# A change to a kernel

A Trainium2 kernel in Tile. Each change is traced through the code before it is run; then its result is given, and at the end why.

## The inputs

From the reference program:

~~~python
D_MODEL = 1024
BATCH = 1
SEQ = 2048
DEPTH = 2
DEC_BATCH = 8
DEC_SEQ = 8
PAST_LEN = 16384
PAGE_SIZE = 128
N_MIXERS = 2
N_A_LAYERS = (DEPTH + N_MIXERS - 1) // N_MIXERS
N_B_LAYERS = DEPTH // N_MIXERS
N_MEM = 256
X_WIDTH = D_MODEL // 4
X_HEADS = 4
X_HEAD_DIM = X_WIDTH // X_HEADS
GDN_WIDTH = 3 * D_MODEL // 4
GDN_DK = 128
GDN_DV = 128
GDN_HEADS = GDN_WIDTH // GDN_DV
QKV_WIDTH = GDN_HEADS * (2 * GDN_DK + GDN_DV)
GDN_CONV = 4
GDN_CHUNK = 64
SC_WIDTH = 3 * D_MODEL // 4
SC_CONV = 3
BRANCH_WIDTH = GDN_WIDTH + X_WIDTH
COLS_A = QKV_WIDTH + 2 * GDN_HEADS + BRANCH_WIDTH + X_WIDTH
COLS_B = 3 * SC_WIDTH + BRANCH_WIDTH + X_WIDTH
EPS = 1e-6
kernel_name = 'hybrid_gdn_shortconv_memxattn_step'
_drawn_inputs = setup_inputs
def setup_inputs(seed: int = 0) -> dict:
    key = jax.random.key(seed)
    ks = jax.random.split(key, 24)
    def nrm(k, shape, scale):
        return jax.random.normal(k, shape, jnp.float32) * scale
    dt = jnp.exp(jax.random.uniform(ks[11], (N_A_LAYERS, GDN_HEADS), jnp.float32,
                                    np.log(1e-3), np.log(1e-1)))
    return {
        'x_prompt': nrm(ks[0], (BATCH, SEQ, D_MODEL), 1.0),
        'x_sample': nrm(ks[1], (DEC_BATCH, DEC_SEQ, D_MODEL), 1.0),
        'mem_prompt': nrm(ks[2], (BATCH, N_MEM, D_MODEL), 1.0),
        'state_gdn': nrm(ks[3], (N_A_LAYERS, DEC_BATCH, GDN_HEADS, GDN_DK, GDN_DV), 0.05),
        'state_gdn_conv': nrm(ks[4], (N_A_LAYERS, DEC_BATCH, GDN_CONV - 1, QKV_WIDTH), 1.0),
        'state_sconv': nrm(ks[5], (N_B_LAYERS, DEC_BATCH, SC_CONV - 1, SC_WIDTH), 1.0),
        'cache_mem_k': nrm(ks[6], (DEPTH, DEC_BATCH, N_MEM, X_HEADS, X_HEAD_DIM), 1.0),
        'cache_mem_v': nrm(ks[7], (DEPTH, DEC_BATCH, N_MEM, X_HEADS, X_HEAD_DIM), 1.0),
        'norm_g': 1.0 + nrm(ks[8], (DEPTH, D_MODEL), 0.02),
        'w_in_a': nrm(ks[9], (N_A_LAYERS, D_MODEL, COLS_A), D_MODEL ** -0.5),
        'conv_w_a': nrm(ks[10], (N_A_LAYERS, GDN_CONV, QKV_WIDTH), GDN_CONV ** -0.5),
        'a_log': jnp.log(jax.random.uniform(ks[12], (N_A_LAYERS, GDN_HEADS), jnp.float32, 1.0, 16.0)),
        'dt_bias': dt + jnp.log(-jnp.expm1(-dt)),
        'o_norm_g': 1.0 + nrm(ks[13], (N_A_LAYERS, GDN_DV), 0.02),
        'w_in_b': nrm(ks[14], (N_B_LAYERS, D_MODEL, COLS_B), D_MODEL ** -0.5),
        'conv_w_b': nrm(ks[15], (N_B_LAYERS, SC_CONV, SC_WIDTH), SC_CONV ** -0.5),
        'mem_norm_g': 1.0 + nrm(ks[16], (D_MODEL,), 0.02),
        'w_mem_kv': nrm(ks[17], (DEPTH, D_MODEL, 2 * X_WIDTH), D_MODEL ** -0.5),
        'w_out': nrm(ks[18], (DEPTH, BRANCH_WIDTH, D_MODEL), BRANCH_WIDTH ** -0.5),
        'final_norm_g': 1.0 + nrm(ks[19], (D_MODEL,), 0.02),
    }
def setup_inputs(seed=0):
    import zlib
    import numpy as np
    out = dict(_drawn_inputs(seed))
    spreads = {}
    factors = {'o_norm_g': 3.9, 'mem_norm_g': 8.116, 'final_norm_g': 8.02, 'cache_mem_k': 3.434}
    for name, (base, spread) in spreads.items():
        noise = np.random.default_rng([zlib.crc32(name.encode()), seed]).standard_normal(out[name].shape)
        drawn = base * np.exp(spread * noise) if base else spread * noise
        out[name] = __import__('jax').numpy.asarray(drawn.astype(out[name].dtype))
    for name, factor in factors.items():
        out[name] = (out[name] * factor).astype(out[name].dtype)
    return out
~~~

## The kernel

This version passes the check below. Parts that the changes do not touch are left out, as marked.

~~~python
from contextlib import ExitStack, contextmanager
import numpy as np
import concourse.bass as bass
import concourse.tile as tile
from concourse import bass_isa, mybir
from concourse._compat import with_exitstack
from concourse.masks import make_identity
F16 = mybir.dt.float16
F32 = mybir.dt.float32
F32R = mybir.dt.float32r
I32 = mybir.dt.int32
AF = mybir.ActivationFunctionType
# ... lines 13 to 16 left out
P = 128
D = 1024
KB = 8
NT = 4
TOK = 512
NS = 64
SB = 8
HEADS = 6
NMEM = 256
NCHK = 16
EPS = 1e-6
TARGET = 13
HOP = 250.0
EXTRA = 50.0
HOPS = {("PE", "DVE"): 200.0, ("PE", "ACT"): 200.0, ("ACT", "PE"): 230.0, ("DVE", "PE"): 210.0, ("DVE", "ACT"): 150.0,
        ("DVE", "POOL"): 170.0, ("ACT", "POOL"): 170.0, ("ACT", "DVE"): 150.0, ("POOL", "DVE"): 60.0, ("POOL", "PE"): 100.0,
# ... lines 33 to 38 stand in the diff
NSTR = 2
W_FIRST = 0
W_LOW, W_HIGH, W_AHEAD = 4, 0, 3
ATT_A, MEM_A = 5, 3
ATT_B, MEM_B = 5, 3
class Flag:
    def __init__(self):
        self.on = False
        self.t = 0.0
    def ok(self):
        return self.on
class Credit:
    def __init__(self, fl, n):
        self.fl = fl
        self.n = n
        self.t = 0.0
    def get(self, k=1):
        while self.n < k or self.t > self.fl.cur.t:
            yield Need(self, k)
        self.n -= k
    def put(self, k=1, after=0.0):
        self.n += k
        self.t = self.fl.cur.t + after
class Need:
    def __init__(self, credit, k):
        self.credit, self.k = credit, k
# ... lines 65 to 69 left out
class Job:
    def __init__(self, prio, gen, t, seq, name):
        self.prio, self.gen, self.t, self.seq, self.name = prio, gen, t, seq, name
        self.eng = None
        self.ready = t
        self.on = None
def where(g):
    while g.gi_yieldfrom is not None and hasattr(g.gi_yieldfrom, "gi_frame"):
        w = g.gi_frame.f_lineno
        g = g.gi_yieldfrom
    return f"{w}>{g.gi_frame.f_lineno}"
class Flow:
    def __init__(self):
        self.clk = {"PE": 0.0, "DVE": 0.0, "ACT": 0.0, "POOL": 0.0, "DMA": 0.0}
        self.jobs = []
        self.seq = 0
        self.cur = Job(0, None, 0.0, 0, "top")
    def op(self, eng, cost):
        j = self.cur
        t = j.t if j.eng in (None, eng) else j.t + HOPS[j.eng, eng] + EXTRA
        start = max(self.clk[eng], t)
        self.clk[eng] = j.t = start + cost
        j.eng = eng
    @contextmanager
    def aside(self):
        j = self.cur
        t, e = j.t, j.eng
        yield
        j.t, j.eng = t, e
    def urge(self, name, prio):
        for j in self.jobs:
# ... lines 101 to 103 left out
    def spawn(self, prio, gen, name=""):
        self.seq += 1
        done = Flag()
        j = Job(prio, self._wrap(gen, done), self.cur.t, self.seq, name)
        self.jobs.append(j)
        self.jobs.sort(key=lambda x: (x.prio, x.seq))
        return done
    def _wrap(self, gen, done):
        yield from gen
        self.set(done)
    def set(self, flag, after=0.0):
        flag.on = True
        flag.t = self.cur.t + after
    def run(self):
        while self.jobs:
            now = self.clk["PE"]
            best, nxt = None, None
            for j in self.jobs:
                if j.on is not None:
                    if not j.on.ok():
                        continue
                    j.ready = max(j.ready, j.on.t + (HOP if isinstance(j.on, Flag) else 0.0))
                    j.on = None
                r = j.ready
                if j.prio >= 4 and j.prio < 9:
                    r = max(r, self.clk["DVE"] - 800.0, self.clk["ACT"] - 800.0, self.clk["POOL"] - 800.0)
# ... lines 130 to 132 left out
                nxt = r if nxt is None else min(nxt, r)
            if best is None:
                assert nxt is not None, "stuck: " + ", ".join(f"{j.name}:{where(j.gen)}" for j in self.jobs)
                self.clk["PE"] = nxt
# ... lines 137 to 139 left out
            best.eng = None
# ... lines 141 to 147 left out
            else:
                best.ready = best.t + (HOP if best.eng is not None else 0.0)
# ... lines 150 to 157 left out
class Eng:
    def __init__(self, fl, name, eng, in_psum):
        self._a = (fl, name, eng, in_psum)
    def __getattr__(self, fn):
        fl, name, eng, in_psum = self._a
        f = getattr(eng, fn)
        def cost(out, args, kw):
            n = count(out)
            aps = [out] + [x for x in args if is_ap(x)]
            if name == "ACT":
                own = sum(1 for k in ("scale", "bias", "accum_out") if is_ap(kw.get(k)))
# ... lines 169 to 181 left out
            if fn == "tensor_tensor":
                h = sum(1 for x in aps if x.dtype == F16)
                return 150.0 + (2.1, 1.88, 1.88, 1.66)[h] * n
            return 120.0 + {"tensor_copy": 3.3, "affine_select": 2.3, "tensor_scalar": 3.5}.get(fn, 1.0) * n
        def call(out, *args, **kw):
            fl.op(name, cost(out, args, kw))
# ... lines 188 to 196 left out
):
# ... lines 198 to 201 left out
    sp = ctx.enter_context(tc.tile_pool(name="sp", bufs=2))
    gp = ctx.enter_context(tc.tile_pool(name="gp", bufs=2))
    tp = ctx.enter_context(tc.tile_pool(name="tp", bufs=2))
# ... lines 205 to 207 left out
    ctx.enter_context(tc.manual_schedule(engines={ET.PE, ET.DVE, ET.Activation, ET.Pool, ET.SP}))
    fl = Flow()
# ... lines 210 to 212 left out
    V = Eng(fl, "DVE", nc.vector, in_psum)
    A = Eng(fl, "ACT", nc.scalar, in_psum)
    G = Eng(fl, "POOL", nc.gpsimd, in_psum)
    def mm(out, lhsT, rhs, start=True, stop=True):
# ... lines 217 to 219 left out
        fl.op("PE", 3.0 + (max(n, 64) / 2.4 if rhs.dtype == F16 else max(n, 128) / 0.6))
        nc.tensor.matmul(out, lhsT=lhsT, rhs=rhs, start=start, stop=stop)
    def tr(out, in_, ident):
        fl.op("PE", 109.0)
        nc.tensor.transpose(out, in_, ident)
    def dma(out, in_):
# ... lines 226 to 229 left out
        fl.clk["DMA"] = max(fl.clk["DMA"], t) + n / 300.0
        nc.sync.dma_start(out, in_)
        return fl.clk["DMA"] + 2000.0
    def until(t):
        return max(0.0, t - fl.cur.t)
    def wait(*flags):
# ... lines 236 to 242 stand in the diff
    wrawc = Credit(fl, 2)
    whlc = Credit(fl, NW)
    ppc = Credit(fl, 2)
    gc_ = Credit(fl, 4)
# ... lines 247 to 257 stand in the diff
    def const(shape, dt, name):
        return cp.tile(shape, dt, tag=name, name=name)
    def bc(ap, shape):
        return ap.to_broadcast(shape)
    def col(ap, n):
        return ap.rearrange("p (o f) -> p o f", o=1).to_broadcast([ap.shape[0], n, ap.shape[1]])
# ... lines 264 to 267 left out
    def pbank():
        return psum("pp", [P, TOK], 2, "psp")
# ... lines 270 to 273 left out
    def piece(name, w=TOK):
        return sp.tile([P, w], F32, tag="pc", name=name, bufs=NPC)
    def tmp(name, w=TOK):
        return sp.tile([P, w], F32, tag="tmp", name=name, bufs=NTMP)
    def k1(name, dt=F32):
        return gp.tile([P, 2, P], dt, tag="k1", name=name, bufs=NK1)
    def k2(name, dt=F32):
        return gp.tile([P, 4, P], dt, tag="k2", name=name, bufs=NK2)
    def kq16(name):
        return gp.tile([P, 2, P], F16, tag="kq", name=name, bufs=NKQ)
    def kh(name, bufs=2):
        return gp.tile([P, P], F32, tag=name, name=name, bufs=bufs)
    def big(name):
        return bigp.tile([P, 2, KB, TOK], F16, tag="big", name=name)
    def tiny(tag, n=4, bufs=3):
        return tp.tile([P, n], F32, tag=tag, name=tag, bufs=bufs)
    def hs_tile(name):
        return sp.tile([P, 2, KB, NS], F16, tag="hs", name=name, bufs=1)
# ... lines 292 to 305 left out
    def pow2(am, n, sc_out, inv_out):
        m = tp.tile([P, n], F32, tag="p2m", name="p2m")
        V.tensor_scalar(m, am, 1e-30, None, op0=ALU.max)
        b = tp.tile([P, n], F32, tag="p2b", name="p2b")
        V.tensor_scalar(b.bitcast(I32), m.bitcast(I32), 0x7F800000, None, op0=ALU.bitwise_and)
        V.tensor_scalar(inv_out.bitcast(I32), b.bitcast(I32), -(TARGET << 23), None, op0=ALU.add)
        V.tensor_scalar(sc_out.bitcast(I32), inv_out.bitcast(I32), -1, 254 << 23, op0=ALU.mult, op1=ALU.add)
    def absmax_all(src_col, n, name):
        am = tp.tile([P, n], F32, tag="am", name=name)
        G.partition_all_reduce(am, src_col, P, bass_isa.ReduceOp.absmax)
        return am
    def gain_scale(g, name):
        mx = tp.tile([P, 1], F32, tag="gmx", name="gmx")
        V.tensor_reduce(mx, g, axis=AX.X, op=ALU.max, apply_absolute_value=True)
        V.tensor_scalar(mx, mx, 32.0, None, op0=ALU.mult)
        am = absmax_all(mx, 1, "gam")
        sc = const([P, 1], F32, name + "_s")
        inv = const([P, 1], F32, name + "_i")
        pow2(am, 1, sc, inv)
        gs = const([P, KB], F32, name + "_g")
        V.tensor_scalar(gs, g, sc, None, op0=ALU.mult)
        return gs, inv
# ... lines 328 to 330 left out
    class W:
        def __init__(self, ap, inv_h, ncols=P):
            self.ap, self.inv_h, self.ncols = ap, inv_h, ncols
            self.ready = Flag()
        def free(self):
            whlc.put()
    def prep(w, raw):
        n = w.ncols
        mx = tp.tile([P, 1], F32, tag="wmx", name="wmx")
        V.tensor_reduce(mx, raw, axis=AX.XY, op=ALU.max, apply_absolute_value=True)
        yield
        am = absmax_all(mx, 1, "wam")
        sc = tp.tile([P, 1], F32, tag="wsc", name="wsc")
        w.inv = tp.tile([P, 1], F32, tag="winv", name="winv", bufs=9)
        yield
        pow2(am, 1, sc, w.inv)
        if w.inv_h is not None:
            w.isc = tp.tile([P, 1], F32, tag="wisc", name="wisc", bufs=9)
# ... lines 349 to 368 left out
    class Mem:
        def __init__(self, u):
            self.u = u
            self.ncols = P
            self.ap = mem_d[:, :, u * P:(u + 1) * P]
            self.ready = Flag()
        def free(self):
            whlc.put()
# ... lines 377 to 387 left out
    def use(w):
        asked[0] = max(asked[0], w.at + 1)
        fl.urge("weights", urgency())
        yield from wait(w.ready)
    def weights(ws):
# ... lines 393 to 402 left out
        for i, w in enumerate(ws):
# ... lines 404 to 407 left out
            if isinstance(w, Mem):
                yield from wait(fl.spawn(2, mem_norm(w, raw), "mem"))
# ... lines 410 to 417 left out
    WA = [[W(wa_d[i], inv0) for i in gr] for gr in groupsA]
    WB = [[W(wb_d[i], inv1) for i in gr] for gr in groupsB]
    WO = [[W(wo_d[l, k], None) for k in range(KB)] for l in range(2)]
# ... lines 421 to 424 left out
    for l, (Wl, att, at) in enumerate(((WA, ATT_A, MEM_A), (WB, ATT_B, MEM_B))):
# ... lines 426 to 435 left out
    def proj(ps, w, H, every=1):
        for k in range(KB):
            mm(ps, w.t[:, 0, k], H[:, 0, k], start=k == 0, stop=False)
            mm(ps, w.t[:, 0, k], H[:, 1, k], start=False, stop=False)
            mm(ps, w.t[:, 1, k], H[:, 0, k], start=False, stop=k == KB - 1)
            if k % every == every - 1 and k < KB - 1:
                yield 0
# ... lines 443 to 486 left out
    def norm_split(X, flags, N, gs, get_H, summer=None, free=None, tm=None):
# ... lines 488 to 490 left out
        H = yield from get_H()
# ... lines 492 to 504 left out
        yield from wait(*[fl.spawn(fl.cur.prio, strand(i), "norm") for i in range(NSTR)])
        gc_.put()
    H = [None] * (NT + 1)
    Hf = [Flag() for _ in range(NT + 1)]
# ... lines 509 to 537 left out
    def xs_norm():
        yield from wait(Hf[XS_AFTER])
# ... lines 540 to 548 left out
        H[NT] = hs_cur[0]
# ... lines 550 to 554 left out
    def kv_proj(l):
# ... lines 556 to 580 left out
        v_ = tmp("vf").rearrange("p (z f) -> p z f", z=2)
# ... lines 582 to 627 left out
    def make_masks():
# ... lines 629 to 631 left out
        V.tensor_scalar(identK, ident, MS, None, op0=ALU.mult)
# ... lines 633 to 642 left out
        prev = ident
        for li in range(6):
# ... lines 645 to 653 left out
            prev = cur
# ... lines 655 to 661 left out
    cwa = const([P, 18, 4], F32, "cwa")
    cwb = const([P, 6, 3], F32, "cwb")
    og = const([P, 1], F32, "og")
# ... lines 665 to 673 left out
        V.tensor_scalar(cwa, cwa, 0.5, None, op0=ALU.mult)
# ... lines 675 to 684 left out
    tab_ok = [Flag() for _ in range(NT + 1)]
    ea = const([P, HEADS], F32, "ea")
    def tables(t, small_done):
# ... lines 688 to 691 left out
        yield from wait(Hf[t])
# ... lines 693 to 726 left out
        V.tensor_tensor(za, za, z, op=ALU.min)
# ... lines 728 to 732 left out
        V.tensor_scalar(e1, e1, 1.0, None, op0=ALU.add)
        V.reciprocal(bt, e1)
        u1 = tmpt("u1")
        V.tensor_scalar(u1, y1, 1.0, None, op0=ALU.add)
# ... lines 737 to 743 left out
        V.tensor_tensor(l1, l1, um, op=ALU.mult)
        V.tensor_scalar(u1, u1, 1.0, None, op0=ALU.is_equal)
        V.tensor_tensor(l1, l1, u1, op=ALU.add)
        V.tensor_tensor(l1, l1, y1, op=ALU.mult)
        V.tensor_scalar(z, z, 0.0, None, op0=ALU.max)
        V.tensor_tensor(l1, l1, z, op=ALU.add)
        V.tensor_tensor(gt, l1, col(ea, n_c), op=ALU.mult)
# ... lines 751 to 755 left out
        if sample:
            G.memset(Gc, 0.0)
            G.memset(Gt, 0.0)
            gm8 = tp.tile([NS, HEADS, SB], F32, tag="gm8", name="gm8", bufs=1)
            for h in range(HEADS):
                V.tensor_scalar(gm8[:, h], bsel, g[:NS, 0, h:h + 1], None, op0=ALU.mult)
        yield
        yield from gc_.get()
        ps = gbank("psG")
        if sample:
            mm(ps[:NS, 2, 0:6], triU8, g[:NS, 0])
            mm(ps[:NS, 2, 8:14], bd8[:NS, :NS], g[:NS, 0])
            mm(ps[:, 3, :HEADS * SB], ones[:NS, :], gm8.rearrange("p h b -> p (h b)"))
# ... lines 769 to 775 left out
        else:
            V.tensor_copy(Gc[:NS, 0], ps[:NS, 2, 0:6])
            V.tensor_copy(Gt[:NS, 0], ps[:NS, 2, 8:14])
            A.activation(eGls.rearrange("p h b -> p (h b)"), ps[:, 3, :HEADS * SB], AF.Exp)
# ... lines 780 to 782 left out
        V.tensor_tensor(Gt, Gt, Gc, op=ALU.subtract)
# ... lines 784 to 786 left out
        x1c.put(2)
    br_sp = [dp.tile([NT, KB, P, TOK], F32, tag=f"br{l}", name=f"br_sp{l}") for l in range(2)]
    brs_sp = [dp.tile([P, KB, NS], F32, tag=f"brs{l}", name=f"brs_sp{l}") for l in range(2)]
    x1_sp = dp.tile([NT, P, KB, TOK], F32, tag="x1", name="x1_sp")
    x1s_sp = dp.tile([P, KB, NS], F32, tag="x1s", name="x1s_sp")
    mxbr = [const([P, NT + 1, KB], F32, f"mxbr{l}") for l in range(2)]
    br_ok = [[[Flag() for _ in range(KB)] for _ in range(NT + 1)] for _ in range(2)]
    wgsc = Credit(fl, 4)
    def finish_br(l, t, blk, br):
        V.tensor_reduce(mxbr[l][:, t, blk:blk + 1], br, axis=AX.X, op=ALU.max, apply_absolute_value=True)
        dma(br_sp[l][t, blk] if t < NT else brs_sp[l][:, blk], br)
        fl.set(br_ok[l][t][blk], 2500.0)
        (pc if t < NT else wgsc).put(1, 2500.0)
    def half_isc(w):
        hi = tp.tile([P, 1], F32, tag="hisc", name="hisc", bufs=4)
        V.tensor_scalar(hi, w.isc, 0.5, None, op0=ALU.mult)
        return hi
    def gate_evac(ps, hisc, wg, N):
        A.activation(wg, ps[:, :N], AF.Tanh, scale=hisc)
        yield
        V.scalar_tensor_tensor(wg, wg, 1.0, ps[:, :N], op0=ALU.add, op1=ALU.mult)
        ppc.put()
    def gate(w, hisc, Ht, N):
        if N == TOK:
            yield from pc.get()
            wg = piece("wg")
        else:
            yield from wgsc.get()
            wg = sp.tile([P, N], F32, tag="wgs", name="wgs", bufs=4)
        yield from use(w)
        yield from ppc.get()
        ps = pbank()
        yield from proj(ps[:, :N], w, Ht)
        done = fl.spawn(0, gate_evac(ps, hisc, wg, N), "gate")
        return wg, done
    def evac(ps, dst):
        A.activation(dst[:, 0], ps, AF.Copy, scale=2.0 ** -QK)
        yield
        V.scalar_tensor_tensor(dst[:, 1], ps, 2.0 ** -QK, dst[:, 0], op0=ALU.mult, op1=ALU.subtract)
        ppc.put()
        yield 0
    def attn_chunk(l, c, xq, sa, ov, wgs, need, last, t):
        yield from wait(*need)
        cs = slice(c * P, (c + 1) * P)
        sm = tiny("asm")
        yield from gc_.get(2)
        psa = [gbank("psc").rearrange("p (z c) f -> p z (c f)", z=2) for _ in range(2)]
        for p in range(2):
            for a in range(2):
                r = slice(64 * a, 64 * a + 64)
                kv = KV[l][0]
                mm(psa[a][:, p], xq[p][r, 0, cs], kv[r, 0, p], start=True, stop=False)
# ... lines 839 to 845 stand in the diff
            V.scalar_tensor_tensor(mx, mx, -1.0, sa, op0=ALU.mult, op1=ALU.mult)
            mxs.append(mx)
        yield from Sc.get()
        bank = sbank("po")
        po = bank[:, 0:2].rearrange("p c (h f) -> p (c h) f", h=2)
        px = bank[:, 2:4]
        for a in range(2):
            yield from Mc.get(2)
            pe = [half("ape") for _ in range(2)]
            for p in range(2):
                A.activation(pe[p], psa[a][:, p], AF.Exp, scale=sa[:, p:p + 1], bias=mxs[a][:, p:p + 1],
# ... lines 857 to 864 left out
            Mc.put(2)
            yield
            yield from Mc.get(2)
            ph, pl = [gp.tile([P, 4, P], F16, tag="k1", name="apT", bufs=NK1) for _ in range(2)]
# ... lines 869 to 873 left out
            for p in range(2):
                hd = 2 * p + a
                ds = slice(hd * 64, hd * 64 + 64)
                for m in range(2):
                    vv = KV[l][1][:, :, m, ds]
                    mm(po[:, hd], ph[:, 2 * p + m], vv[:, 0], start=m == 0, stop=False)
                    mm(po[:, hd], ph[:, 2 * p + m], vv[:, 1], start=False, stop=False)
                    mm(po[:, hd], pl[:, 2 * p + m], vv[:, 0], start=False, stop=m == 1)
            Mc.put(2)
        rs = tiny("ars", bufs=2)
# ... lines 884 to 892 left out
        yield
        for p in range(2):
            V.scalar_tensor_tensor(wgs[p][:, cs], px[:, p], ov[:, p:p + 1], wgs[p][:, cs], op0=ALU.mult, op1=ALU.mult)
        Sc.put()
        if last:
# ... lines 898 to 904 stand in the diff
        yield from o4c.get()
        yield from gc_.get()
        sT = k2("sT").rearrange("p (z c) f -> p z (c f)", z=2)
        psT = gbank("psT").rearrange("p c f -> p (c f)").rearrange("p (m b q f) -> p m b q f", m=2, b=SB, q=2)
        for q in range(4):
# ... lines 910 to 931 left out
        mx = tiny("smx", 2, bufs=2)
        V.tensor_reduce(mx, pR.rearrange("p (z m) f -> p z (m f)", z=2), axis=AX.X, op=ALU.max)
        V.tensor_scalar(mx, mx, -0.125, None, op0=ALU.mult)
        sm = tiny("ssm", 2, bufs=2)
# ... lines 936 to 987 left out
    def attn_group(l, ws, Hs, Hfs, kv_done):
        for w in ws[2:]:
            yield from use(w)
        with fl.aside():
            hscs = [half_isc(ws[2]), half_isc(ws[3])]
        sa, ov = [const([P, 2], F32, f"{nm}{l}") for nm in ("sa", "ov")]
        def scales():
            yield from wait(kv_done)
            for p in range(2):
                yield from wait(ws[p].ready)
                V.scalar_tensor_tensor(sa[:, p:p + 1], ws[p].isc, 0.125 * 4.0 ** QK, kisc[l][:, p:p + 1], op0=ALU.mult, op1=ALU.mult)
                V.tensor_tensor(ov[:, p:p + 1], hscs[p], visc[l][:, p:p + 1], op=ALU.mult)
        scaled = fl.spawn(2, scales(), "scales")
        chunks = []
        for t in range(NT):
            yield from wait(Hfs[t])
            xq, need = [], [scaled]
            for p in range(2):
                yield from pc.get()
                xq.append(sp.tile([P, 2, TOK], F16, tag="pc", name="xq", bufs=NPC))
                yield from ppc.get()
                ps = pbank()
                yield from proj(ps, ws[p], Hs[t])
                need.append(fl.spawn(3, evac(ps, xq[p]), "xq"))
            wgs = []
            for p in range(2):
                wg, d = yield from gate(ws[2 + p], hscs[p], Hs[t], TOK)
# ... lines 1015 to 1021 stand in the diff
                bigc.put()
        yield from wait(Hfs[NT])
        yield from xoc.get()
        xbd = k1("xbd").rearrange("p z f -> p (z f)").rearrange("p (b q f) -> p b q f", b=SB, q=2)
        with fl.aside():
            G.memset(xbd, 0.0)
        need = [kv_done] + chunks[-1:]
        for p in range(2):
            yield from ppc.get()
            ps = pbank()
            yield from proj(ps[:, :NS], ws[p], Hs[NT])
            def ev(ps=ps, p=p):
                pv = ps[:, :NS].rearrange("p (b s) -> p b s", s=8)
                for a in range(2):
                    r = slice(64 * a, 64 * a + 64)
                    A.activation(xbd[r, :, p, 8 * a:8 * a + 8], pv[r], AF.Copy, scale=ws[p].isc[r])
                ppc.put()
                yield 0
            need.append(fl.spawn(3, ev(), "xbd"))
        wgs = []
        for p in range(2):
            wg, d = yield from gate(ws[2 + p], hscs[p], Hs[NT], NS)
            wgs.append(wg)
            need.append(d)
        for w in ws:
            w.free()
        return fl.spawn(2, attn_sample(l, xbd, wgs, hscs, need), "attn_s")
    gcp = const([P, 18, 3], F32, "gcp")
    def conv_silu(blk, ps, w, cw, t, prev, halo, dst):
        if t < NT:
            yield from tmpc.get()
            acc = tmp("cacc")
            A.activation(acc, ps, AF.Copy, scale=cw[:, 3:4])
            yield
            for j in (2, 1, 0):
                o = 3 - j
                V.scalar_tensor_tensor(acc[:, o:], ps[:, :TOK - o], cw[:, j:j + 1], acc[:, o:], op0=ALU.mult, op1=ALU.add)
                if prev is not None:
                    V.scalar_tensor_tensor(acc[:, :o], prev[:, j:], cw[:, j:j + 1], acc[:, :o], op0=ALU.mult, op1=ALU.add)
                yield 0
            V.tensor_copy(halo, ps[:, TOK - 3:])
            ppc.put()
            if t == NT - 1:
                V.tensor_scalar(gcp[:, blk], halo, w.isc, None, op0=ALU.mult)
        else:
            yield from srawc.get()
            raw = sp.tile([P, SB, 11], F32, tag="raws", name="raws", bufs=2)
            dma(raw[:, :, 0:3], gc_d[:, blk])
            A.activation(raw[:, :, 3:], ps[:, :NS].rearrange("p (b s) -> p b s", s=8), AF.Copy, scale=w.isc)
            ppc.put()
            yield 3000.0
            dma(gcs_o[:, blk], raw[:, :, 8:11])
            acc = sp.tile([P, SB, 8], F32, tag="caccs", name="caccs", bufs=2)
            tap = lambda j: raw[:, :, j:j + 8]
            A.activation(acc, tap(0), AF.Copy, scale=cwa[:, blk, 0:1])
            yield
            for j in range(1, 4):
                yield 0
                V.scalar_tensor_tensor(acc, tap(j), cwa[:, blk, j:j + 1], acc, op0=ALU.mult, op1=ALU.add)
            acc = acc.rearrange("p b s -> p (b s)")
        yield
        A.activation(dst, acc, AF.Tanh)
        yield
        V.scalar_tensor_tensor(dst, dst, 1.0, acc, op0=ALU.add, op1=ALU.mult)
        (tmpc if t < NT else srawc).put()
    def rows(x, n, C):
        return x[:n, :n].rearrange("p (o f) -> p o f", o=1).to_broadcast([n, C, n])
    class Item:
        def __init__(self, h, t, kt, qt, v):
            self.h, self.t, self.k, self.q, self.v = h, t, kt, qt, v
            self.C = C = 4 if t < NT else 1
            self.n = P if t < NT else NS
            self.hc = min(C, 2)
            self.nh = C // self.hc
            self.c0 = 1 + 4 * t if t < NT else 0
            self.cs = [slice(c * self.n, (c + 1) * self.n) for c in range(C)]
            for nm in ("kd", "vt", "aq", "u", "M", "dd"):
                setattr(self, nm, [None] * self.nh)
            for nm in ("M_ok", "kd_ok", "vt_ok", "aq_ok", "u_ok", "rinv_ok", "D_ok"):
                setattr(self, nm, [Flag() for _ in range(self.nh)])
            self.rq_ok = Flag()
        def at(self, x, c):
            return x[c // self.hc][:, c % self.hc]
    def wy_decay(it):
        n, hc, h = it.n, it.hc, it.h
        yield from ddc.get(it.nh)
        for i in range(it.nh):
            c0 = it.c0 + i * hc
            gm = [kq16("gm") for _ in range(2)]
            for w in range(2):
                gv = ghl[:n, w, c0:c0 + hc, h].rearrange("p (c o) -> p c o", o=1)
                G.tensor_tensor(gm[w][:n, :hc, :n], rows(sLh, n, hc), bc(gv, [n, hc, n]), op=ALU.mult)
            yield
            yield from gc_.get()
            pd = gbank("pd")
            mm(pd[:n, :hc, :n], identh[:n, :n], rows(negm if n == P else negm8, n, hc), start=True, stop=False)
            for z in range(hc):
                mm(pd[:n, z, :n], gm[0][:n, z, :n], triUh[:n, :n], start=False, stop=False)
                mm(pd[:n, z, :n], gm[1][:n, z, :n], triUh[:n, :n], start=False, stop=z == hc - 1)
            it.dd[i] = k1("dd")
            yield
            A.activation(it.dd[i][:n, :hc, :n], pd[:n, :hc, :n], AF.Exp, scale=1.0 / GS)
            gc_.put()
            fl.set(it.D_ok[i])
    def wy_k(it, ready):
        n, hc, h, C, c0 = it.n, it.hc, it.h, it.C, it.c0
        sse, rk = tiny("sse"), tiny("rk")
        it.b, it.rinv = tiny("bb", bufs=5), tiny("rinv")
# ... lines 1130 to 1174 left out
    def wy_q(it, ready):
        n, hc, h, C = it.n, it.hc, it.h, it.C
        ssq = tiny("ssq")
        it.rq = tiny("rq", bufs=5)
        yield from wait(ready)
        yield from gc_.get()
        pq = gbank("pqt")
        for c in range(C):
            tr(pq[:n, c], it.q[:, it.cs[c]], ident)
        yield
        jk = kh("jk", 1)
        for c in range(C):
            A.activation(jk[:n], pq[:n, c], AF.Square, accum_out=ssq[:n, c:c + 1])
        gc_.put()
        yield
        V.tensor_scalar(ssq[:n, :C], ssq[:n, :C], EPS, None, op0=ALU.add)
        yield
        with fl.aside():
            G.tensor_tensor(it.rq[:n, :C], ssq[:n, :C], mhalf[:n, :C], op=ALU.pow)
            fl.set(it.rq_ok)
        idc = rows(ident, n, hc)
        for i in range(it.nh):
            yield from wait(it.M_ok[i])
            with fl.aside():
                G.tensor_tensor(it.dd[i][:n, :hc, :n], it.dd[i][:n, :hc, :n], idc, op=ALU.add)
        yield from gc_.get()
        pqk = gbank("pqk")
        for c in range(C):
            mm(pqk[:n, c, :n], it.k[:, it.cs[c]], it.q[:, it.cs[c]])
        yield 900.0
        for i in range(it.nh):
            it.aq[i] = it.dd[i]
            V.tensor_tensor(it.aq[i][:n, :hc, :n], pqk[:n, i * hc:(i + 1) * hc, :n], it.dd[i][:n, :hc, :n], op=ALU.mult)
            fl.set(it.aq_ok[i])
        gc_.put()
    def wy_v(it, ready):
        n, hc, C = it.n, it.hc, it.C
        yield from wait(ready, it.rinv_ok[0])
        yield from vtc.get(it.nh)
        yield from gc_.get()
        pv = gbank("pv")
        for c in range(C):
            tr(pv[:n, c], it.v[:, it.cs[c]], ident)
        if it.t < NT:
            pc.put()
        yield
        for i in range(it.nh):
            it.vt[i] = k1("vt")
            for z in range(hc):
                c = i * hc + z
                A.activation(it.vt[i][:n, z], pv[:n, c], AF.Copy, scale=it.rinv[:n, c:c + 1])
            fl.set(it.vt_ok[i])
        gc_.put()
    def wy_inv(it, i):
# ... lines 1229 to 1251 left out
        fl.cur.eng = "PE"
# ... lines 1253 to 1328 left out
        it.u[i] = k1("u1")
# ... lines 1330 to 1334 left out
    def scan(it, prev, tail_args):
        h = it.h
        yield from wait(*prev)
# ... lines 1338 to 1392 left out
        fl.spawn(3, head_tail(it, o4, sso, *tail_args), "tail")
    def head_tail(it, o4, sso, wg, ogh, gate_done):
        C, n, h, t = it.C, it.n, it.h, it.t
        yield from wait(it.rq_ok)
        m = tp.tile([P, 4], F32, tag="hm", name="hm")
# ... lines 1398 to 1400 left out
        r = tp.tile([P, 4], F32, tag="hr", name="hr")
# ... lines 1402 to 1417 left out
        N = C * n
        src = po.rearrange("p c f -> p (c f)")[:, :N]
        V.scalar_tensor_tensor(wg, src, ogh, wg, op0=ALU.mult, op1=ALU.mult)
        gc_.put()
        yield 0
        finish_br(0, t, h, wg)
    def scan_sample(it, kq, prev, tail_args):
        n, c, h = NS, 0, it.h
        yield from wait(*prev)
# ... lines 1427 to 1431 left out
        ps = sbank("psS")
        pcv = ps[:, 0].rearrange("p (z f) -> p z f", z=2)
        for b in range(SB):
            bs = slice(b * 8, b * 8 + 8)
            mm(pcv[:, :, bs], S0[:, b], kq[:, :, bs])
# ... lines 1437 to 1460 left out
        sso = tiny("sso")
# ... lines 1462 to 1464 left out
        fl.spawn(3, head_tail(it, o4, sso, *tail_args), "tail_s")
# ... lines 1466 to 1478 left out
                V.scalar_tensor_tensor(S0[:, bb], S0[:, bb], eGls[:, h, bb:bb + 1], pS[:, b], op0=ALU.mult, op1=ALU.add)
            Sc.put()
            yield
        dma(sgs_o[h], S0)
        for cr in (kdc, vtc, ddc, uc):
# ... lines 1484 to 1545 stand in the diff
    scp = const([P, 6, 2], F32, "scp")
    scs = sci
    def mul_evac(ps, dst, scale):
        A.activation(dst, ps, AF.Copy, scale=scale)
        ppc.put()
        yield 0
    def sconv_mix(j, t, cg, psx, wx, prev, nh, cg_done, x_free, accs):
        yield from wait(cg_done)
        if t < NT:
            yield from pc.get()
            raw = piece("raw")
            V.scalar_tensor_tensor(raw, psx, wx.isc, cg, op0=ALU.mult, op1=ALU.mult)
            ppc.put()
# ... lines 1559 to 1563 left out
            G.tensor_copy(nh, raw[:, TOK - 2:])
            yield
            for i in (1, 0):
                o = 2 - i
                V.scalar_tensor_tensor(acc[:, o:], raw[:, :TOK - o], cwb[:, j, i:i + 1], acc[:, o:], op0=ALU.mult, op1=ALU.add)
                if prev is not None:
                    V.scalar_tensor_tensor(acc[:, :o], prev[:, i:], cwb[:, j, i:i + 1], acc[:, :o], op0=ALU.mult, op1=ALU.add)
                yield 0
            pc.put()
        else:
            yield from srawc.get()
            raw = sp.tile([P, SB, 11], F32, tag="raws", name="raws", bufs=2)
            G.tensor_copy(raw[:, :, 0:2], sci[:, j])
            V.scalar_tensor_tensor(raw[:, :, 2:10], psx[:, :NS].rearrange("p (b s) -> p b s", s=8), wx.isc,
                                   cg.rearrange("p (b s) -> p b s", s=8), op0=ALU.mult, op1=ALU.mult)
            ppc.put()
            x_free()
            G.tensor_copy(scs[:, j], raw[:, :, 8:10])
            acc = sp.tile([P, SB, 8], F32, tag="caccs", name="caccs", bufs=2)
# ... lines 1583 to 1590 left out
        accs.append(acc)
    def sconv_out(j, t, psb, wb, hisc, wg, accs, need):
        yield from wait(need[0])
        acc = accs[0]
        N = acc.shape[1]
        V.scalar_tensor_tensor(acc, psb[:, :N], wb.isc, acc, op0=ALU.mult, op1=ALU.mult)
        ppc.put()
        yield from wait(need[1])
        V.scalar_tensor_tensor(wg[0], acc, hisc, wg[0], op0=ALU.mult, op1=ALU.mult)
        (tmpc if t < NT else srawc).put()
        yield 0
        finish_br(1, t, j, wg[0])
    def sconv_group(j, ws):
        wc, wx, wb, wg_ = ws
        hisc = None
        prev = None
        for t in range(NT + 1):
            N = TOK if t < NT else NS
            yield from wait(H1f[t])
            yield from use(wc)
            yield from ppc.get()
            ps = pbank()
            yield from proj(ps[:, :N], wc, H1[t])
# ... lines 1614 to 1617 left out
            else:
                cg = sp.tile([P, NS], F32, tag="vs", name="cgs", bufs=2)
                fr = lambda: None
            d = fl.spawn(4, mul_evac(ps[:, :N], cg, wc.isc), "cg")
            yield from use(wx)
            yield from ppc.get()
            ps = pbank()
            yield from proj(ps[:, :N], wx, H1[t])
            nh = None
            if t < NT:
                nh = scp[:, j] if t == NT - 1 else tp.tile([P, 2], F32, tag="halo2", name="halo2")
            accs = []
            mixed = fl.spawn(4, sconv_mix(j, t, cg, ps, wx, prev, nh, d, fr, accs), "mix")
            prev = nh
            yield from use(wb)
            yield from ppc.get()
            ps = pbank()
            yield from proj(ps[:, :N], wb, H1[t])
            wgl = []
            gd = Flag()
            yield from use(wg_)
            if hisc is None:
                with fl.aside():
                    hisc = half_isc(wg_)
            fl.spawn(4, sconv_out(j, t, ps, wb, hisc, wgl, accs, (mixed, gd)), "sout")
            wg, d2 = yield from gate(wg_, hisc, H1[t], N)
# ... lines 1644 to 1653 left out
    def hl_job(l, t, out):
# ... lines 1655 to 1658 left out
        V.tensor_reduce(am, am8, axis=AX.X, op=ALU.max)
        sc = tp.tile([P, 1], F32, tag="bsc", name="bsc")
        inv = tp.tile([P, 1], F32, tag="binv", name="binv", bufs=4)
# ... lines 1662 to 1706 left out
    def out_group(l, src, src_s, consume):
        ws = WO[l]
# ... lines 1709 to 1712 left out
        for i, (t, cs) in enumerate(units):
            N = cs.stop - cs.start
            yield from wait(ready[l][t])
            fl.set(started[l][t])
            hl, inv = hl_of[l][t][0]
# ... lines 1718 to 1722 left out
            isc8 = tp.tile([P, KB], F32, tag="isc8", name="isc8", bufs=3)
            fl.spawn(4, consume(t, cs, xt, fs), "norm")
            for k in range(KB):
                w = ws[k]
                yield from use(w)
                with fl.aside():
                    V.tensor_tensor(isc8[:, k:k + 1], w.inv, inv, op=ALU.mult)
                if N == TOK:
                    yield from pc.get()
                    xo = piece("xo")
                    landed = dma(xo, src[t, :, k])
                elif t < NT:
                    yield from x1c.get()
# ... lines 1736 to 1739 left out
                xt.append(xo)
                yield from ppc.get()
                ps = pbank()
                yield from proj(ps[:, :N], w, hl[:, :, :, cs])
                if i + 1 == len(units):
                    w.free()
                def ev(ps=ps, xo=xo, k=k, t=t, N=N, isc8=isc8, landed=landed, fs=fs):
                    yield until(landed)
                    V.scalar_tensor_tensor(xo, ps[:, :N], isc8[:, k:k + 1], xo, op0=ALU.mult, op1=ALU.add)
                    ppc.put()
# ... lines 1750 to 1754 left out
                fl.spawn(3, ev(), "xo")
            if t < NT and cs.stop == TOK:
                bigc.put()
            elif t == NT and l == 0:
# ... lines 1759 to 1762 left out
                fl.spawn(3, st(), "x1s")
    H1 = [None] * (NT + 1)
    H1f = [Flag() for _ in range(NT + 1)]
    def next_norm(t, cs, xt, fs):
        def get_H():
            if t < NT:
                yield from bigc.get()
# ... lines 1770 to 1773 left out
        yield from norm_split(xt, fs, TOK if t < NT else NS, gs1, get_H, G, pc.put if t < NT else None)
        if t == NT:
            pc.put()
        fl.set(H1f[t])
    def final(t, cs, xt, fs):
        N = cs.stop - cs.start
        rb = yield from row_scale(xt, fs, N, G, (tmpc0, tmp0))
        for k in range(KB):
# ... lines 1782 to 1784 left out
            if t < NT:
                (pc if N == TOK else x1c).put()
# ... lines 1787 to 1790 left out
        if t == NT:
            pc.put()
# ... lines 1793 to 1797 left out
    def small():
        d = fl.spawn(3, small_loads(), "small")
# ... lines 1800 to 1803 left out
        def tables_job():
            for t in range(NT + 1):
                yield from tables(t, d)
                fl.set(tab_ok[t])
        fl.spawn(3, masks_job(), "masks")
        fl.spawn(3, tables_job(), "tables")
        yield 0
    def main():
        for h in range(HEADS):
            if h == HEADS - 1:
# ... lines 1814 to 1822 stand in the diff
            if ATT_A == HEADS:
                yield from attn_group(0, WA[0], H, Hf, kv_done[0])
        yield from out_group(0, x_d, xs_d, next_norm)
        for j in range(HEADS):
            if j == HEADS - 1:
                fl.spawn(HLP, hl_all(1), "hl")
            if j == ATT_B:
                yield from attn_group(1, WB[0], H1, H1f, kv_done[1])
            yield from sconv_group(j, WB[1 + j])
        if ATT_B == HEADS:
            yield from attn_group(1, WB[0], H1, H1f, kv_done[1])
        yield from out_group(1, x1_sp, x1s_sp, final)
        dma(scp_o, scp)
        dma(scs_o, scs)
    fl.spawn(W_FIRST, weights(order), "weights")
# ... lines 1838 to 1848 stand in the diff
    fl.spawn(9, main(), "main")
    fl.run()
_OUTS = [
    ("y", (NT, P, KB, TOK)),
    ("ys", (P, KB, NS)),
    ("sgp", (HEADS, P, P)),
    ("gcp", (P, 18, 3)),
    ("scp", (P, 6, 2)),
    ("kp", (2, P, 2, NMEM)),
    ("vp", (2, 2, P, 2 * P)),
    ("sgs", (HEADS, P, SB, P)),
# ... lines 1860 to 1862 left out
def _layout(i):
    a = {k: np.asarray(v) for k, v in i.items()}
# ... lines 1865 to 1875 left out
    out = {
        "x": a["x_prompt"][0].reshape(NT, TOK, KB, P).transpose(0, 3, 2, 1),
        "xs": a["x_sample"].reshape(NS, KB, P).transpose(2, 1, 0),
# ... lines 1879 to 1887 left out
        "cwa": a["conv_w_a"][0].reshape(4, 18, P).transpose(2, 1, 0),
        "al": rows(a["a_log"][0]),
        "dtb": rows(a["dt_bias"][0]),
        "og": a["o_norm_g"][0].reshape(P, 1),
# ... lines 1892 to 1898 left out
    return {k: np.ascontiguousarray(v) for k, v in out.items()}
def _unlayout(r):
    y = r["y"].transpose(0, 3, 2, 1).reshape(1, NT * TOK, D)
    ys = r["ys"].transpose(2, 1, 0).reshape(SB, 8, D)
    sgp = r["sgp"].reshape(1, 1, HEADS, P, P)
# ... lines 1904 to 1907 left out
    sgs = r["sgs"].transpose(2, 0, 1, 3).reshape(1, SB, HEADS, P, P)
# ... lines 1909 to 1911 left out
def kernel(**inputs):
# ... lines 1913 to 1916 left out
    for name, a in _layout(inputs).items():
        arrays["in_" + name] = a
        args.append(nc.dram_tensor("in_" + name, a.shape, mybir.dt.from_np(a.dtype), kind="ExternalInput").ap())
    for name, shape in _OUTS:
        args.append(nc.dram_tensor("out_" + name, shape, F32, kind="ExternalOutput").ap())
# ... lines 1922 to 1925 left out
~~~

## The check

Each version is built for the chip and then run in the instruction-level simulator with its race detector on. The run must end, and the outputs must be finite and agree with the reference within bounds. A version can fail by a data race, a semaphore race, a deadlock, NaN or inf, wrong values, a read of memory that it has not written, or a refusal by the build. The simulator fills memory that was never written with NaN and refuses most reads of bytes that still belong to an earlier tile. Tile gives a tile its slot at its first write; tiles of one tag take their slots in the order in which the code first writes them, while other ready work may be reordered; a deadlock over slots is found when the kernel is built.

## Change 1, to the kernel above

~~~diff
--- before.py
+++ after.py
@@ -33,6 +33,10 @@
         ("POOL", "ACT"): 100.0, ("PE", "POOL"): 200.0}
 MS = 4096.0
 GS = 64.0
+ATN = 2
+X1 = 20
+NKO = 3
+PAIRS = [(0, 0), (0, 1), (1, 0), (1, 1), (0, 2), (0, 3), (0, 4), (1, 2), (1, 3), (1, 4)]
 XS_AFTER = 0
 XV = 4
 HLP = 3
@@ -236,7 +240,7 @@
         for f in flags:
             if not f.on or f.t + HOP > fl.cur.t:
                 yield f
-    NPC, NTMP, NW = 11, 4, 8
+    NPC, NTMP, NW = 11, 5, 8
     pc = Credit(fl, NPC)
     tmpc = Credit(fl, NTMP)
     srawc = Credit(fl, 2)
@@ -247,11 +251,10 @@
     Sc = Credit(fl, 2)
     bigc = Credit(fl, 4)
     GDN = (5, 5, 3, 6, 6, 4)
-    GDN0 = (2, 2, 1, 2, 2, 2)
     XO = 2
-    NK1 = sum(GDN) + XO
-    gdnc = kdc, vtc, uc, Mc, ddc, ulc = [Credit(fl, n) for n in GDN0]
-    x1c = Credit(fl, NK1 - sum(GDN0))
+    NK1 = sum(GDN) + XO - NKO
+    kdc, vtc, uc, Mc, ddc, ulc = [Credit(fl, n) for n in GDN]
+    x1c = Credit(fl, X1)
     NKQ = 14
     NK2 = 4
     o4c = Credit(fl, 2)
@@ -839,7 +842,9 @@
                 mm(psa[a][:, p], xq[p][r, 0, cs], kv[r, 1, p], start=False, stop=False)
                 mm(psa[a][:, p], xq[p][r, 1, cs], kv[r, 0, p], start=False, stop=True)
         yield
-        mxs, pes = [], []
+        if last:
+            pc.put(2)
+        mxs = []
         for a in range(2):
             mx = tiny("amx", 2, bufs=4)
             V.tensor_reduce(mx, psa[a], axis=AX.X, op=ALU.max)
@@ -898,7 +903,6 @@
             for p in range(2):
                 yield 0
                 finish_br(l, t, 6 + p, wgs[p])
-            pc.put(2)
     xoc = Credit(fl, XO)
     def attn_sample(l, xbd, wgs, hscs, need):
         yield from wait(*need)
@@ -1015,7 +1019,7 @@
                 wgs.append(wg)
                 need.append(d)
             for c in range(4):
-                prior = chunks[-2:-1]
+                prior = chunks[-ATN:1 - ATN]
                 chunks.append(fl.spawn(2, attn_chunk(l, c, xq, sa, ov, wgs, need + prior + (chunks[-1:] if c == 3 else []), c == 3, t),
                                        "attn"))
             if (ATT_A, ATT_B)[l] == HEADS:
@@ -1484,62 +1488,68 @@
             cr.put()
         wrawc.put(1, 2500.0)
     items = []
-    def head_group(h, ws):
-        wk, wq, wv, wg_ = ws
-        hisc = ogh = None
-        halo = [None, None, None]
-        cws = []
-        for t in range(NT + 1):
-            yield from wait(Hf[t])
-            if t < NT:
-                yield from pc.get(3)
-                kt_, qt_, v_ = piece("kt"), piece("qt"), piece("v")
+    class Head:
+        def __init__(self, h):
+            self.h, self.ws = h, WA[1 + h]
+            self.halo = [None, None, None]
+            self.cws = []
+            self.prev = []
+    heads = [Head(h) for h in range(HEADS)]
+    def head_tile(hd, t):
+        h, halo, cws = hd.h, hd.halo, hd.cws
+        wk, wq, wv, wg_ = hd.ws
+        yield from wait(Hf[t])
+        if t < NT:
+            yield from pc.get(3)
+            kt_, qt_, v_ = piece("kt"), piece("qt"), piece("v")
+        else:
+            kq = sp.tile([P, 2, NS], F32, tag="kqs", name="kqs", bufs=2)
+            kt_, qt_ = kq[:, 0], kq[:, 1]
+            v_ = sp.tile([P, NS], F32, tag="vs", name="vs", bufs=2)
+        it = Item(h, t, kt_, qt_, v_)
+        start = [tab_ok[t]]
+        dn = []
+        for i, (blk, w, dst) in enumerate(((6 + h, wk, kt_), (h, wq, qt_), (12 + h, wv, v_))):
+            yield from use(w)
+            yield from ppc.get()
+            ps = pbank()
+            yield from proj(ps[:, :TOK if t < NT else NS], w, H[t])
+            if t == NT:
+                w.free()
+            if t == 0:
+                cw = tp.tile([P, 4], F32, tag="cws", name="cws", bufs=7)
+                with fl.aside():
+                    V.tensor_scalar(cw, cwa[:, blk], w.isc, None, op0=ALU.mult)
+                cws.append(cw)
+            nh = tp.tile([P, 3], F32, tag="halo", name="halo", bufs=8)
+            dn.append(fl.spawn(0, conv_silu(blk, ps, w, cws[i], t, halo[i], nh, dst), f"conv{i}"))
+            halo[i] = nh
+            if i == 0:
+                fl.spawn(3, chain(start, wy_decay(it)), "decay")
+                fl.spawn(3, chain(start, wy_k(it, dn[0])), "wy_k")
+                for z in range(it.nh):
+                    fl.spawn(1, wy_inv(it, z), f"inv{z}")
+            elif i == 1:
+                fl.spawn(3, chain(start, wy_q(it, dn[1])), "wy_q")
             else:
-                kq = sp.tile([P, 2, NS], F32, tag="kqs", name="kqs", bufs=2)
-                kt_, qt_ = kq[:, 0], kq[:, 1]
-                v_ = sp.tile([P, NS], F32, tag="vs", name="vs", bufs=2)
-            it = Item(h, t, kt_, qt_, v_)
-            start = [tab_ok[t]]
-            dn = []
-            for i, (blk, w, dst) in enumerate(((6 + h, wk, kt_), (h, wq, qt_), (12 + h, wv, v_))):
-                yield from use(w)
-                yield from ppc.get()
-                ps = pbank()
-                yield from proj(ps[:, :TOK if t < NT else NS], w, H[t])
-                if t == NT:
-                    w.free()
-                if t == 0:
-                    cw = tp.tile([P, 4], F32, tag="cws", name="cws", bufs=4)
-                    with fl.aside():
-                        V.tensor_scalar(cw, cwa[:, blk], w.isc, None, op0=ALU.mult)
-                    cws.append(cw)
-                nh = tp.tile([P, 3], F32, tag="halo", name="halo", bufs=5)
-                dn.append(fl.spawn(0, conv_silu(blk, ps, w, cws[i], t, halo[i], nh, dst), f"conv{i}"))
-                halo[i] = nh
-                if i == 0:
-                    fl.spawn(3, chain(start, wy_decay(it)), "decay")
-                    fl.spawn(3, chain(start, wy_k(it, dn[0])), "wy_k")
-                    for z in range(it.nh):
-                        fl.spawn(1, wy_inv(it, z), f"inv{z}")
-                elif i == 1:
-                    fl.spawn(3, chain(start, wy_q(it, dn[1])), "wy_q")
-                else:
-                    fl.spawn(3, chain(start, wy_v(it, dn[2])), "wy_v")
-            yield from use(wg_)
-            if hisc is None:
-                with fl.aside():
-                    hisc = half_isc(wg_)
-                    ogh = tiny("ogh", 1)
-                    V.tensor_tensor(ogh, og, hisc, op=ALU.mult)
-            wg, gd = yield from gate(wg_, hisc, H[t], TOK if t < NT else NS)
-            if t == NT:
-                wg_.free()
-            ta = (wg, ogh, gd)
-            prev = [items[-1].scan_done] if 0 < t < NT else []
-            if h == HEADS - 1 and t < NT and ATT_A < HEADS:
-                bigc.put()
-            it.scan_done = fl.spawn(0, scan(it, prev, ta) if t < NT else scan_sample(it, kq, prev, ta), "scan")
-            items.append(it)
+                fl.spawn(3, chain(start, wy_v(it, dn[2])), "wy_v")
+        yield from use(wg_)
+        if t == 0:
+            with fl.aside():
+                hd.hisc = half_isc(wg_)
+                hd.ogh = tiny("ogh", 1)
+                V.tensor_tensor(hd.ogh, og, hd.hisc, op=ALU.mult)
+        wg, gd = yield from gate(wg_, hd.hisc, H[t], TOK if t < NT else NS)
+        if t == NT:
+            wg_.free()
+        ta = (wg, hd.ogh, gd)
+        prev = hd.prev if t < NT else []
+        if h == HEADS - 1 and t < NT and ATT_A < HEADS:
+            bigc.put()
+        it.scan_done = fl.spawn(0, scan(it, prev, ta) if t < NT else scan_sample(it, kq, prev, ta), "scan")
+        if t < NT:
+            hd.prev = [it.scan_done]
+        items.append(it)
     def chain(flags, gen):
         yield from wait(*flags)
         yield from gen
@@ -1814,9 +1824,10 @@
                 fl.spawn(HLP, hl_all(0), "hl")
             if h == ATT_A:
                 yield from attn_group(0, WA[0], H, Hf, kv_done[0])
-            yield from head_group(h, WA[1 + h])
+            for hh, t in PAIRS if h == 0 else [] if h == 1 and len(PAIRS) > NT + 1 else [(h, t) for t in range(NT + 1)]:
+                yield from head_tile(heads[hh], t)
         def store_gcp():
-            yield from wait(items[-2].scan_done)
+            yield from wait(heads[-1].prev[0])
             dma(gcp_o, gcp)
         fl.spawn(3, store_gcp(), "gcp")
         for _ in range(1):
@@ -1838,11 +1849,6 @@
     for t in range(NT):
         for u in range(2):
             fl.spawn(3, x_unit(t, u), "x")
-    def room():
-        yield from wait(*tab_ok)
-        for c, a, b in zip(gdnc, GDN, GDN0):
-            c.put(a - b)
-    fl.spawn(3, room(), "room")
     fl.spawn(3, xs_norm(), "xs")
     fl.spawn(3, small(), "small")
     fl.spawn(3, kv_job(), "kv")
~~~

### Trace

1. The hunks, in order.
 - Constants: `ATN = 2`, `X1 = 20`, `NKO = 3` and a list `PAIRS` of ten (head, tile) pairs.
 - `NTMP` 4 to 5: tag "tmp" and its credit.
 - `GDN0` goes. The six GDN credits start at (5, 5, 3, 6, 6, 4), `x1c` at 20, and tag "k1" gets `NK1 = sum(GDN) + XO - NKO`.
 - `attn_chunk`: `pc.put(2)` moves from the tail to just after the score matmuls, and `pes` goes.
 - `prior` becomes `chunks[-ATN:1 - ATN]`.
 - `head_group` becomes `Head` plus `head_tile`; tag "cws" 4 to 7, "halo" 5 to 8; `prev` is kept per head.
 - `main` walks `PAIRS` for heads 0 and 1; `store_gcp` waits on `heads[-1].prev[0]`.
 - `room()` is removed.

2. Slice of `prior`. With ATN = 2, `chunks[-2:-1]` results, the same as before. `pes` has no printed reader; the printed loop makes its own `pe`. Closed.

3. Are the `xq` pieces given up too early? The `mm(psa[a][:, p], xq[p][r, ...])` lines are the printed readers of `xq`, and the put comes after the last of them and a `yield`. Other chunks of the tile matter as well. Chunk 3 waits on `chunks[-1:]`, chunk 2, and on `prior`, chunk 1. Chunk 2 waited on `prior`, which was chunk 0. So all four chunks' score matmuls are issued before the put. `wgs` also sits in tag "pc", but its credit comes back in `finish_br`. The new piece's first write is issued after these readers, and Tile puts the wait on the slot. Nothing is read from a reused slot.

4. Space. A "k1" tile is 2·128·4 = 1024 bytes per partition, so 3 fewer give back 3072. One more "tmp" takes 512·4 = 2048. Three "cws" of 16 bytes and three "halo" of 12 bytes, even padded, are far below the remaining 1024. The sum does not grow.

5. "cws", 7 slots. `(0,0)` writes three and `(1,0)` three more: 6 live. Head 2 starts after `(1,4)`, and its second one needs a slot of head 0. The last reader there is `conv_silu` at `(0,3)`, since the sample branch uses `cwa`. That lies four pairs earlier. Four slots would have been short; seven suffice.

6. "halo", 8 slots. After `(0,1)` head 0 keeps three until `(0,2)`. `(1,0)` adds three: 6. In `(1,1)` each conv reads `prev` before `V.tensor_copy(halo, ...)`, so the peak is 7, or 8 with one overlapping conv; `ppc` of 2 limits that overlap. `(0,2)` reads `hd.halo` of head 0, not of head 1, because `halo` is now a per-head list. At t = NT the `nh` is never written and takes no slot. Closed.

7. "hisc" with 4 and "ogh" with 3 slots. Heads 0 and 1 hold one each. Head 2 takes the third "ogh", and head 3 needs head 0's, whose last reader is the tail of `(0,4)`. A whole head of work lies between. `hd.hisc` and `hd.ogh` are set at t == 0, and every head's first pair has t = 0: `(0,0)` and `(1,0)` come before their later tiles. No name is read before it is set.

8. Weights. Heads 0 and 1 use eight weights at once, and `NW = 8`. Head 0 frees at `(0,4)`, before which only `(1,0)` and `(1,1)` touch head 1. So eight resident weights suffice, provided that the hidden `order` puts these eight first; its lines are left out. `asked[0] = max(...)` copes with going back from head 1 to head 0.

9. Order of `scan`. For t = 0 `hd.prev` is empty, later it is the scan of the same head. In sequence: `(0,0)` none; `(0,1)` after `(0,0)`; `(1,0)` none; `(1,1)` after `(1,0)`; `(0,2)` after `(0,1)`; `(1,2)` after `(1,1)`. With `items[-1]` the `(0,2)` scan would have waited for head 1, so the per-head list is right. Does the carried state survive a second head between? Lines 1338 to 1392 hold it and are left out; `scan` sets `h = it.h`, and no state is passed in from `head_tile`. The printed lines show no sharing.

10. `PAIRS` coverage. Head 0 has tiles 0, 1, 2, 3, 4 and head 1 has 0, 1, 2, 3, 4, each ascending. `len(PAIRS)` is 10 > 5, so h = 1 walks an empty list; h = 2 to 5 walk five tiles. `bigc.put()` stays with head 5. `store_gcp` waits on the scan of `(5,3)`, which `items[-2]` was before. No tile is skipped or repeated.

11. The "k1" slots. Now 29 + 2 - 3 = 28. The credits sum to 29 for GDN, 20 for `x1c` and 2 for `xoc`: 51. Before, 11 + 20 + 2 = 33 stood against 31, and `room` added 18 only after all `tab_ok`. So the credits do not bound the slots, and the block that kept GDN small until all tables were done has gone. Can live tiles exceed 28?

12. Steady state first. `vtc.get(it.nh)` and `ddc.get(it.nh)` take two at a time for prompt items. The ceiling of the six is 5 + 5 + 3 + 6 + 6 + 4 = 29, one over 28. `xbd` could add some, but a credit is held before its tile's first write as well, so credits out exceed slots in use. All six classes at their ceiling at one moment is unlikely.

13. Start-up. GDN jobs of tile t start on `tab_ok[t]`, and `tables` waits for `Hf[t]`. While `(0,0)` runs, the norms of later tiles may hold up to 20 through `x1c`, whose gets in `x_unit` are left out. One item holds 2 dd, 2 kd and 2 vt, plus its M, u and ul: about ten. 20 + 10 would pass 28 and the build could then find a cycle. Against this, a head tile is 4·24 matmuls of 512 columns, about 20 µs by the cost in `mm`, so a second item's tiles arrive when much of the later `x` has been consumed, and the two peaks need not meet. This stays a risk that printed lines do not decide.

14. Forecast. No race or wrong read shows: every write into a reused slot is ordered by Tile, and the per-head lists keep halos and scans apart. The riskiest new access is the first write of a "k1" tile with 28 slots against 51 credits. What speaks for it is the pace of the PE, not a hard bound. A slot deadlock is the main way to fail; a pass is more likely.

Verdict before the run: it passes the check (chance of passing: 62 in 100).

### Result

The version passed the check.

## Why change 1 passed

A near version deadlocked:

~~~text
DeadlockException: Deadlock detected!
Tile cws_1902 (needed by I-1903, InstTensorScalarPtr from kernel.py::195) is waiting for a slot of tag 'cws' (without tag= or offset=, a tile's tag is its name) of pool 'tp' (bufs=4); all of that tag's slots are held by cws_1792, cws_627, cws_819, cws_899.
If the tiles on a line above must be live at the same time, raise bufs= for their tag or give some of them another tag.
  line 1946, in kernel: with tile.TileContext(nc) as tc:
~~~

From that version to this one (the hunks that bear on the fault; 11 others are left out):

~~~diff
--- before.py
+++ after.py
@@ -1522,9 +1518,9 @@
                 w.free()
             if t == 0:
-                cw = tp.tile([P, 4], F32, tag="cws", name="cws", bufs=4)
+                cw = tp.tile([P, 4], F32, tag="cws", name="cws", bufs=7)
                 with fl.aside():
                     V.tensor_scalar(cw, cwa[:, blk], w.isc, None, op0=ALU.mult)
                 cws.append(cw)
-            nh = tp.tile([P, 3], F32, tag="halo", name="halo", bufs=5)
+            nh = tp.tile([P, 3], F32, tag="halo", name="halo", bufs=8)
             dn.append(fl.spawn(0, conv_silu(blk, ps, w, cws[i], t, halo[i], nh, dst), f"conv{i}"))
             halo[i] = nh
~~~

It could most easily have broken at the tags that two interleaved heads now share. `PAIRS` puts `(1, 0)` and `(1, 1)` before `(0, 2)`. At `(1, 0)` head 1 writes three `cws` tiles while head 0's three must still serve `conv_silu(..., cws[i], ...)` at `(0, 2)` and `(0, 3)`: six live. `bufs=7` holds them.

The near version had `bufs=4`, and no hunk printed as bearing on the fault changes the order of the pairs. Its message shows four holders and `cws_1902` waiting. The holders are likely head 0's three (`cws_627`, `cws_819`, `cws_899`) and head 1's first (`cws_1792`), so `cws_1902` is head 1's second. Head 0's readers on DVE are written later in the code, and `tc.manual_schedule` keeps each engine's written order, so no slot can come free first. The rule is in the message: tiles of one tag that must be live together need that many `bufs`, or some of them another tag.

`halo` would likely have been next (not run alone): head 0 keeps three for `(0, 2)` and head 1 adds three, six against 5; now 8. The old order ran head 0 through its last tile before head 1, and that protected four and five slots.

For `k1`, 51 credits exceed 28 slots, and no printed line bounds the overlap; the finished build shows that this order has no slot cycle.

On a chip. No chip run of this version is shown, and a pass in the simulator leaves that open.

The trace in hindsight. The forecast was right. Step 5 decided it: six live `cws`, and "Four slots would have been short; seven suffice."

False in step 5: "That lies four pairs earlier"; `(0, 3)` is five pairs before head 2's first, with four pairs between.

False in step 6: "the peak is 7, or 8 with one overlapping conv". Each conv's last read of `prev` precedes its `V.tensor_copy(halo, ...)`, so every copy replaces its own predecessor and six are live. The verdict on eight slots stands.

Steps 8 and 9 rested on the hidden `order` and scan lines; step 12 guessed the `kdc` get and step 13 the item's "about ten". The result settles these doubts for the checker, and the `k1` doubt of steps 11 to 14: no cycle arose.

To carry over. When two loops that ran one after the other are interleaved, recount for each tag the tiles that the paused loop still has to read plus those of the other loop that must be live at the same time, and compare the sum with that tag's `bufs`.
